# Transformer block: gated FFNs, token mixers, split-precision and seven-product matmuls

A Trainium2 kernel in Tile, and a series of changes to it. Each change is traced through the code, then its result is given.

The kernel keeps the hidden state in eight SBUF tiles `h` and runs FFN and mixing stages over it; each fp32 operand of `proj` and `times` is split into an F32R `hi` and `lo`, and TensorE adds three products per block into a PSUM bank. In `ffn_seven`, `modulate_full` writes the normalised input into four `u_full` tiles, `eight_pair` multiplies a pair of 128-wide column blocks directly, and `seven_pair` makes a pair from seven block products, whose operand differences `Seven` keeps in `self.sums`. Its weights arrive by DMA on the sync queue, accumulating DMAs on the gpsimd queue form weight sums, ScalarE does copies and activations, and VectorE does sums and subtractions. Finished pairs sit in tags `mh` and `ml` until `proj`, with the weights from `down_tiles`, has read them for their contribution to `h`. Semaphores and slot releases come from the tracked accesses to each tile; a tag's slots are handed out in the code order of first writes.

## The inputs

The reference program's inputs, by name, type and shape:

~~~text
x: float32 [1, 512, 1024]
c: float32 [1, 1024]
w_ada: float32 [1, 1024, 9216]
b_ada: float32 [1, 9216]
norm1_g: float32 [1, 1024]
ffn1_w_gu: float32 [1, 1024, 5632]
ffn1_w_down: float32 [1, 2816, 1024]
norm2_g: float32 [1, 1024]
w_mix_in: float32 [1, 1024, 5120]
b_merge: float32 [1, 2, 1024]
conv_w: float32 [1, 3, 512]
w_conv_out: float32 [1, 512, 1024]
w_attn_out: float32 [1, 512, 1024]
w_out: float32 [1, 1024, 1024]
norm3_g: float32 [1, 1024]
ffn2_w_gu: float32 [1, 1024, 5632]
ffn2_w_down: float32 [1, 2816, 1024]
final_g: float32 [1024]
p_2: float32 [1, 1, 512, 256]
norm_mix_g_2: float32 [1, 1024]
w_in_2: float32 [1, 1024, 7184]
b_f_2: float32 [1, 16]
gmlp_ln_g_2: float32 [1, 1024]
gmlp_ln_b_2: float32 [1, 1024]
gmlp_w_s_2: float32 [1, 8, 128, 128]
gmlp_b_s_2: float32 [1, 8, 128]
w_branch_a_2: float32 [1, 1024, 1024]
w_branch_b_2: float32 [1, 1024, 1024]
w_out_2: float32 [1, 1024, 1024]
norm_ffn_g_2: float32 [1, 1024]
w_up_2: float32 [1, 1024, 5632]
conv_w_2: float32 [1, 3, 5632]
conv_b_2: float32 [1, 5632]
w_down_2: float32 [1, 2816, 1024]
norm_ple_g_2: float32 [1, 1024]
w_ple_2: float32 [1, 256, 1024]
w_ple_gate_2: float32 [1, 1024, 1024]
norm_final_g_2: float32 [1024]
~~~

## The kernel

This version passes the check below. Parts that the changes do not touch are left out, as marked.

~~~python
from contextlib import ExitStack, nullcontext
import concourse.bass as bass
import concourse.tile as tile
from concourse import mybir
from concourse.masks import make_identity
from concourse._compat import with_exitstack
F32 = mybir.dt.float32
F32R = mybir.dt.float32r
AF = mybir.ActivationFunctionType
ALU = mybir.AluOpType
P = 128
D = 1024
S = 512
KT = D // P
NB = S // P
FF = 2816
NF = FF // P
EPS = 1e-6
NEG = -1e30
@with_exitstack
def kernel_body(
    ctx: ExitStack, tc: tile.TileContext,
# ... lines 23 to 27 left out
):
    nc = tc.nc
    PSUM = bass.MemoryType.PSUM
    const = ctx.enter_context(tc.tile_pool(name="const", bufs=1))
    wp = ctx.enter_context(tc.tile_pool(name="wp", bufs=2))
    hp = ctx.enter_context(tc.tile_pool(name="hp", bufs=1))
    up = ctx.enter_context(tc.tile_pool(name="up", bufs=KT))
    sp = ctx.enter_context(tc.tile_pool(name="sp", bufs=2))
    ps = ctx.enter_context(tc.tile_pool(name="ps", bufs=4, space=PSUM))
    dr = ctx.enter_context(tc.tile_pool(name="dr", bufs=1, space=bass.MemoryType.DRAM))
    def mm_bank(shape=(P, S)):
        return ps.tile(list(shape), F32, tag="mm", name="mm_ps", bufs=3)
    def z_bank(shape=(P, S)):
        return ps.tile(list(shape), F32, tag="z", name="z_ps")
    def o_bank():
        return ps.tile([P, S], F32, tag="po", name="po_ps", bufs=1)
    ident = const.tile([P, P], F32, name="ident")
    make_identity(nc, ident)
    ones_col = const.tile([P, 1], F32, name="ones_col")
    nc.gpsimd.memset(ones_col, 1.0)
    mhalf = const.tile([P, NB], F32, name="mhalf")
    nc.gpsimd.memset(mhalf, -0.5)
    cols_a = const.tile([P, 88], F32, name="cols_a")
    cols_b = const.tile([P, 120], F32, name="cols_b")
    cols_c = const.tile([P, 132], F32, name="cols_c")
    modc = const.tile([P, 72], F32, name="modc")
    gmod_t = const.tile([P, 3, KT], F32, name="gmod")
    gate_t = const.tile([P, 3, KT], F32, name="gate")
    csil = const.tile([P, KT], F32, name="csil")
    gcomb = const.tile([P, KT], F32, name="gcomb")
    sel = const.tile([P, 1], F32, name="sel_col")
# ... lines 59 to 61 left out
    def set_tables(name):
        tc.keep_in_program_order(nc.scalar.preload_act_table_set(name))
    def row(ap, n):
        return ap.rearrange("(r f) -> r f", f=P)[0:n]
    with tc.tile_pool(name="stage", bufs=1) as stage:
        st_a = stage.tile([88, P], F32, name="st_a")
        st_b = stage.tile([120, P], F32, name="st_b")
        st_c = stage.tile([66, 2, P], F32, name="st_c")
        xs = stage.tile([P, NB, D], F32, name="xs")
        junk = stage.tile([P, D], F32, name="junk")
        ssx = stage.tile([P, NB], F32, name="ssx")
# ... lines 73 to 79 left out
        def raw_tile():
            return wp.tile([P, 8 * 256], F32, tag="raw", name="w_raw")
        def load_w(src, kt, n):
            raw = raw_tile()
            v = raw[:, 0:kt * n].rearrange("p (k n) -> p k n", n=n)
            nc.sync.dma_start(out=v, in_=src.rearrange("(k p) n -> p k n", p=P))
            return raw
        def load_pair(src_a, src_b, kt, n):
            raw = raw_tile()
            v = raw[:, 0:kt * 2 * n].rearrange("p (k two n) -> p k two n", two=2, n=n)
            nc.sync.dma_start(out=v[:, :, 0, :], in_=src_a.rearrange("(k p) n -> p k n", p=P))
            nc.sync.dma_start(out=v[:, :, 1, :], in_=src_b.rearrange("(k p) n -> p k n", p=P))
            return raw
        def load_stack(src_a, src_b, n):
            raw = raw_tile()
            v = raw.rearrange("p (k n) -> p k n", n=n)
            kt = src_a.shape[0] // P
            nc.sync.dma_start(out=v[:, 0:kt, :], in_=src_a.rearrange("(k p) n -> p k n", p=P))
            nc.sync.dma_start(out=v[:, kt:2 * kt, :],
                              in_=src_b.rearrange("(k p) n -> p k n", p=P))
            return raw
        def split_w(src, hi=None, lo=None):
            if hi is None:
                shape = [P, src.shape[1], src.shape[2]]
                hi, lo = (
                    wp.tile([P, 8 * P], F32R, tag=tag, name=tag, bufs=4)[
                        :, 0:shape[1] * shape[2]].rearrange("p (k n) -> p k n", n=shape[2])
                    for tag in ("whi", "wlo"))
            nc.scalar.activation(out=hi, in_=src, func=AF.Copy)
            nc.vector.tensor_tensor(out=lo, in0=src, in1=hi.bitcast(F32), op=ALU.subtract)
            return hi, lo
        def by_feature(raw, kt=KT):
            v = raw[:, 0:kt * 256].rearrange("p (k n) -> p k n", n=256)
            return [split_w(v[:, :, r * P:(r + 1) * P]) for r in range(2)]
        def by_row(raw, kt, n):
            v = raw[:, 0:kt * n].rearrange("p (k n) -> p k n", n=n)
            step = 8 * P // n
            out = []
            for k0 in range(0, kt, step):
                hi, lo = split_w(v[:, k0:k0 + step, :])
                out += [(hi[:, k, :], lo[:, k, :]) for k in range(step)]
            return out
        def by_row_wide(src):
            out = []
            for k0 in range(0, KT, 4):
                out += by_row(load_w(src[P * k0:P * (k0 + 4), :], 4, S), 4, S)
            return out
        def proj(acc, w, u, k0=0, cols=slice(0, S)):
            whi, wlo = w
            n = len(u)
            for k in range(n):
                uhi, ulo = u[k]
                a = whi[:, k0 + k, :]
                b = wlo[:, k0 + k, :]
                nc.tensor.matmul(acc, lhsT=a, rhs=uhi[:, cols], start=k == 0, stop=False)
                nc.tensor.matmul(acc, lhsT=a, rhs=ulo[:, cols], start=False, stop=False)
                nc.tensor.matmul(acc, lhsT=b, rhs=uhi[:, cols], start=False, stop=k == n - 1)
# ... lines 137 to 147 left out
        def split_act(src, pool, tag, bufs=None):
            kw = {} if bufs is None else {"bufs": bufs}
            hi = pool.tile([P, S], F32R, tag=tag + "h", name=tag + "_hi", **kw)
            lo = pool.tile([P, S], F32R, tag=tag + "l", name=tag + "_lo", **kw)
            nc.scalar.activation(out=hi, in_=src, func=AF.Copy)
            nc.vector.tensor_tensor(out=lo, in0=src, in1=hi.bitcast(F32), op=ALU.subtract)
            return hi, lo
        ada_acc = [None]
        def ada_chunk(g, pool):
            q = g % 4
            v = pool.tile([P, KT, 256], F32, tag="adaw", name="ada_w")
            nc.sync.dma_start(out=v, in_=w_ada[0][:, 256 * g:256 * (g + 1)].rearrange(
                "(k p) n -> p k n", p=P))
            if q == 0:
                ada_acc[0] = pool.tile([P, 4, 256], F32, tag="ada", name="ada_acc", bufs=1)
# ... lines 163 to 176 left out
            rows = pool.tile([P, 256], F32, tag="arow", name="ada_rows", bufs=1)
# ... lines 178 to 182 left out
            ada_end(pa[:, 0:2, :, 0].rearrange("p r q -> p q r"), 2 * (g - 3), 8)
        def ada_end(pa, f0, n):
            m = modc[:, f0:f0 + n]
            if n == 8:
# ... lines 187 to 200 left out
        def shift(sub, j):
            f = (sub * 3) * KT + j
            return modc[:, f:f + 1]
        def gmod(sub, j):
            return gmod_t[:, sub, j:j + 1]
        def gate(sub, j):
            return gate_t[:, sub, j:j + 1]
        h = [hp.tile([P, S], F32, name=f"h{j}") for j in range(KT)]
        ALL = slice(0, S)
        HALVES = (slice(0, S // 2), slice(S // 2, S))
        last_pow = [None]
        def inv_of(ss):
            n = ss.shape[1]
            v = sp.tile([P, NB], F32, tag="var", name="var")[:, 0:n]
            nc.vector.tensor_scalar(out=v, in0=ss, scalar1=1.0 / D, scalar2=EPS, op0=ALU.mult,
                                    op1=ALU.add)
            inv = sp.tile([P, NB], F32, tag="inv", name="inv", bufs=4)[:, 0:n]
            last_pow[0] = nc.gpsimd.tensor_tensor(out=inv, in0=v, in1=mhalf[:, 0:n], op=ALU.pow)
            return inv
        def bcast(inv, bank):
            pb = bank()
            for m in range(inv.shape[1]):
                nc.tensor.matmul(pb[:, m * P:(m + 1) * P],
                                 lhsT=inv[:, m:m + 1].to_broadcast([P, P]), rhs=ident,
                                 start=True, stop=True)
            return pb
        class Stat:
            def __init__(self):
                self.acc = sp.tile([P, S], F32, tag="acc", name="acc", bufs=2)
            def add(self, j, cols=ALL, scale=1.0):
                if j == 0:
                    nc.scalar.activation(out=self.acc[:, cols], in_=h[j][:, cols], func=AF.Square,
                                         scale=scale)
                    return
                sq = sp.tile([P, S], F32, tag="wk", name="sq")
                nc.scalar.activation(out=sq[:, cols], in_=h[j][:, cols], func=AF.Square,
                                     scale=scale)
                nc.vector.tensor_add(out=self.acc[:, cols], in0=self.acc[:, cols],
                                     in1=sq[:, cols])
            def total(self, cols=ALL):
                pv = z_bank()
                m0 = cols.start // P
                n = cols.stop // P - m0
                for m in range(n):
                    self.last = nc.tensor.matmul(
                        pv[:, m:m + 1], lhsT=self.acc[:, (m0 + m) * P:(m0 + m + 1) * P],
                        rhs=ones_col, start=True, stop=True)
                return pv[:, 0:n]
        def new_u():
            return [tuple(up.tile([P, S], F32R, tag=tag, name=tag) for tag in ("uh", "ul"))
                    for _ in range(KT)]
        def modulate(sub, u, pb, cols=ALL):
            for j in range(KT):
                hi, lo = (t[:, cols] for t in u[j])
                t = sp.tile([P, S], F32, tag="wk", name="ut")[:, cols]
# ... lines 256 to 262 left out
        def behind(nxt, j, cols):
            if nxt is None or j < KT - 1 or cols.start == 0:
                return nullcontext()
            return tc.issue_after(nxt.st.last.ins)
        class Modulated:
            def __init__(self, sub):
                self.sub = sub
                self.st = Stat()
                self.pieces = []
            def add(self, j, cols):
                self.st.add(j, cols)
                if j == KT - 1:
                    pb = bcast(inv_of(self.st.total(cols)), z_bank if self.pieces else o_bank)
                    self.pieces.append((pb, cols))
            def operand(self):
                u = new_u()
                for pb, cols in self.pieces:
                    modulate(self.sub, u, pb, cols)
                return u
        def down_tiles(src, kt, by_halves=True):
            pieces = {}
            steps = [(j, ALL) for j in range(KT)]
            if by_halves:
                steps = steps[:6] + [(j, cols) for cols in HALVES for j in range(6, KT)]
            for j, cols in steps:
                q = j // 2
                if q not in pieces:
                    pieces[q] = by_feature(load_w(src[:, 256 * q:256 * (q + 1)], kt, 256), kt)
                yield j, cols, pieces[q][j % 2]
        def scaled(j, g, u=None, cols=ALL):
            if u is None:
                u = tuple(up.tile([P, S], F32R, tag=tag, name=tag) for tag in ("uh", "ul"))
            hi, lo = (t[:, cols] for t in u)
            nc.scalar.activation(out=hi, in_=h[j][:, cols], func=AF.Copy, scale=g[:, j:j + 1])
            nc.vector.scalar_tensor_tensor(out=lo, in0=h[j][:, cols], scalar=g[:, j:j + 1],
                                           in1=hi.bitcast(F32), op0=ALU.mult, op1=ALU.subtract)
            return u
        ple_d = dr.tile([P, NB, D], F32, name="ple_d")
        pin = stage.tile([P, NB, 256], F32, name="pin")
# ... lines 302 to 310 left out
        ple = stage.tile([P, NB, D], F32, name="ple")
        def embed(m):
            for hf in range(2):
                pe = mm_bank()
                proj_tok(pe, w, pT, m * P, hf * S, S)
                nc.scalar.activation(out=ple[:, m, hf * S:(hf + 1) * S], in_=pe, func=AF.Copy)
# ... lines 317 to 338 left out
        for half in range(2):
# ... lines 340 to 343 left out
            for kind in range(2):
                c0 = kind * D + 512 * half
                pr = z_bank()
                for kk in range(2):
                    wa = stage.tile([P, 4, 512], F32, tag="wa", name="wa", bufs=4)
# ... lines 349 to 357 left out
                rows = stage.tile([P, 512], F32, tag="rows", name="rows", bufs=2)
# ... lines 359 to 375 left out
        modulate(0, u, bcast(inv0, o_bank))
        tc.keep_in_program_order(nc.sync.dma_start(out=ple_d, in_=ple))
        pt = z_bank()
        nc.tensor.transpose(pt[:, 0:120], st_b, ident[0:120, 0:120])
        nc.vector.tensor_copy(out=cols_b, in_=pt[:, 0:120])
        nc.vector.tensor_mul(out=gcomb, in0=g_fin, in1=g_mix)
        pt = z_bank()
        for q in range(2):
# ... lines 384 to 388 left out
    def ffn_first(u, w_gu, w_down, sub, on_final, nxt=None, side=None, early=()):
        with tc.tile_pool(name=f"ffn{sub}", bufs=2) as fp:
            for pi, (f0, f1) in enumerate(parts):
                ms = []
                for f in range(f0, f1):
                    if f < len(early):
                        raw = early[f]
                    else:
                        raw = load_pair(w_gu[:, f * P:(f + 1) * P],
                                        w_gu[:, FF + f * P:FF + (f + 1) * P], KT, P)
# ... lines 399 to 403 left out
                    sg = fp.tile([P, S], F32, tag="sg", name="sg")
                    nc.scalar.activation(out=sg, in_=pg, func=AF.Silu)
                    m = fp.tile([P, S], F32, tag="m", name="m")
                    nc.vector.tensor_mul(out=m, in0=sg, in1=pu)
                    ms.append(split_act(m, fp, "m", 14))
                    if side is not None:
                        side(f, fp)
                kt = f1 - f0
                last = pi == len(parts) - 1
                for j, cols, w in down_tiles(w_down[f0 * P:f1 * P], kt, last):
                    pd = mm_bank()[:, 0:cols.stop - cols.start]
                    with behind(nxt, j, cols):
                        proj(pd, w, ms, cols=cols)
                    nc.vector.scalar_tensor_tensor(out=h[j][:, cols], in0=pd,
                                                   scalar=gate(sub, j), in1=h[j][:, cols],
                                                   op0=ALU.mult, op1=ALU.add)
                    if last:
                        on_final(j, cols)
    H1, H2 = HALVES
    HK = KT // 2
    class Seven:
        def __init__(self, pool):
            self.pool = pool
            self.sums = []
        def operand(self, u, full, tag):
            self.u = u
            self.raw = [self.pool.tile([P, 4, 256], F32, tag=tag, name="usum")
                        for _ in range(HK)]
            self.full = full
        def steps(self):
            for k in range(HK):
                t = self.raw[k]
                b11, b12 = self.full[k][:, H1], self.full[k][:, H2]
                b21, b22 = self.full[k + HK][:, H1], self.full[k + HK][:, H2]
                nc.vector.tensor_sub(out=t[:, 0], in0=b11, in1=b12)
                nc.vector.tensor_sub(out=t[:, 2], in0=b12, in1=b22)
                nc.vector.tensor_sub(out=t[:, 1], in0=t[:, 2], in1=b11)
                nc.vector.tensor_add(out=t[:, 3], in0=t[:, 1], in1=b21)
                hi, lo = (self.pool.tile([P, 4, 256], F32R, tag=tag, name=tag, bufs=HK)
                          for tag in ("uth", "utl"))
                nc.scalar.activation(out=hi, in_=t, func=AF.Copy)
                nc.vector.tensor_tensor(out=lo, in0=t, in1=hi.bitcast(F32), op=ALU.subtract)
                self.sums.append((hi, lo))
        def times(self, acc, w, block, start):
            whi, wlo = w
            first = None
            for r in range(2):
                a = acc[:, r * 256:(r + 1) * 256]
                rows = slice(r * P, (r + 1) * P)
                for k in range(HK):
                    uhi, ulo = block(k)
                    last = k == HK - 1
                    with nullcontext() if first is None else tc.issue_after(first.ins):
                        i = nc.tensor.matmul(a, lhsT=whi[:, k, rows], rhs=uhi,
                                             start=start and first is None, stop=False,
                                             skip_group_check=True)
                        if first is None:
                            first = i
                        nc.tensor.matmul(a, lhsT=whi[:, k, rows], rhs=ulo, start=False,
                                         stop=False, skip_group_check=True)
                        nc.tensor.matmul(a, lhsT=wlo[:, k, rows], rhs=uhi, start=False,
                                         stop=last, skip_group_check=True)
        def plain(self, k0, cols):
            return lambda k: tuple(t[:, cols] for t in self.u[k0 + k])
        def diff(self, i):
            return lambda k: tuple(t[:, i, :] for t in self.sums[k])
        def ev(self):
            return self.pool.tile([P, S], F32, tag="ev", name="ev", bufs=5)
        def load(self, a1, a2):
            def block(out, src):
                nc.sync.dma_start(out=out, in_=src.rearrange("(k p) n -> p k n", p=P))
            half = D // 2
            w11, w21, s1 = (self.pool.tile([P, HK, 256], F32, tag="ra", name="w_sum", bufs=6)
                            for _ in range(3))
            raw = raw_tile()
            w12, w22 = (raw[:, i * 1024:(i + 1) * 1024].rearrange("p (k n) -> p k n", n=256)
                        for i in range(2))
            block(s1, a2[0:half])
            block(w22, a2[half:D])
            block(w11, a1[0:half])
            block(w21, a2[0:half])
            block(w12, a1[half:D])
            return w11, w12, w21, w22, s1
        def run(self, weights, upper, lower):
            w11, w12, w21, w22, s1 = weights
            def add(to, of):
                nc.gpsimd.dma_start(out=to, in_=of, accum_op=ALU.add)
            def copy(acc):
                v = self.ev()
                nc.scalar.activation(out=v, in_=acc, func=AF.Copy)
                return v
            add(s1, w22)
            add(w21, w11)
            q5 = split_w(s1)
            add(s1, w11)
            cc = z_bank()
            self.times(cc, q5, self.diff(0), True)
            v5 = copy(cc)
            q7 = split_w(w21)
            cd = z_bank()
            self.times(cd, q7, self.diff(2), True)
            v7 = copy(cd)
            p1 = split_w(w11)
            ca = z_bank()
            self.times(ca, p1, self.plain(0, H1), True)
            v1 = copy(ca)
            q6 = split_w(s1)
            add(s1, w12)
            cb = z_bank()
            self.times(cb, q6, self.diff(1), True)
            nc.vector.tensor_add(out=v1, in0=v1, in1=cb)
            p2 = split_w(w12)
            self.times(ca, p2, self.plain(HK, H1), False)
            upper(ca, 0)
            nc.vector.tensor_add(out=v5, in0=v5, in1=v1)
            nc.vector.tensor_sub(out=v7, in0=v7, in1=v5)
            q4 = split_w(w22)
            self.times(cd, q4, self.diff(3), False)
            q3 = split_w(s1)
            self.times(cc, q3, self.plain(HK, H2), False)
            nc.vector.tensor_add(out=v5, in0=cc, in1=v1)
            upper(v5, 1)
            lower(v7, 1)
            nc.vector.tensor_sub(out=v1, in0=cd, in1=v1)
            lower(v1, 0)
    def modulate_full(sub, u, full, pb, cols):
        for j in range(KT):
            hi, lo = (t[:, cols] for t in u[j])
            t = sp.tile([P, S], F32, tag="wk", name="ut")[:, cols]
            nc.vector.scalar_tensor_tensor(out=t, in0=h[j][:, cols], scalar=gmod(sub, j),
                                           in1=pb[:, 0:cols.stop - cols.start],
                                           op0=ALU.mult, op1=ALU.mult)
            nc.scalar.activation(out=hi, in_=t, func=AF.Identity, bias=shift(sub, j))
            nc.scalar.activation(out=full[j][:, cols], in_=t, func=AF.Identity,
                                 bias=shift(sub, j))
            nc.vector.tensor_tensor(out=lo, in0=full[j][:, cols], in1=hi.bitcast(F32),
                                    op=ALU.subtract)
    def ffn_seven(nxt, w_gu, w_down, sub, on_final):
        with tc.tile_pool(name=f"ffn{sub}", bufs=4) as fp:
            u = new_u()
            full = []
            for _ in range(HK):
                t = fp.tile([P, 2, S], F32, tag="mh", name="u_full")
                full += [t[:, 0], t[:, 1]]
            for pb, cols in nxt.pieces:
                modulate_full(sub, u, full, pb, cols)
            seven = Seven(fp)
            def split_m(m, hi, lo):
                nc.scalar.activation(out=hi, in_=m, func=AF.Copy)
                nc.vector.tensor_tensor(out=lo, in0=m, in1=hi.bitcast(F32), op=ALU.subtract)
            def m_pair():
                return tuple(fp.tile([P, 2, S], F32R, tag=tag, name=name)
                             for tag, name in (("mh", "m_hi"), ("ml", "m_lo")))
            def eight_pair(f0):
                made = []
                for r in range(2):
                    f = f0 + r
                    wg, wu = by_feature(load_pair(w_gu[:, f * P:(f + 1) * P],
                                                  w_gu[:, FF + f * P:FF + (f + 1) * P], KT, P))
                    for cols in HALVES if f == 0 else (ALL,):
                        n = cols.stop - cols.start
                        pg = mm_bank()[:, 0:n]
                        proj(pg, wg, u, cols=cols)
                        pu = mm_bank()[:, 0:n]
                        proj(pu, wu, u, cols=cols)
                        sg = seven.ev()[:, 0:n]
                        nc.scalar.activation(out=sg, in_=pg, func=AF.Silu)
                        nc.vector.tensor_mul(out=sg, in0=sg, in1=pu)
                        made.append((sg, r, cols))
                    if r == 0:
                        if f == 0:
                            seven.steps()
                        pair = m_pair()
                    for sg, r, cols in made:
                        split_m(sg, *(t[:, r, cols] for t in pair))
                    made = []
                return pair
            def seven_pair(f0):
                pair = m_pair()
                cols = slice(f0 * P, (f0 + 2) * P)
                weights = seven.load(w_gu[:, cols], w_gu[:, FF + f0 * P:FF + (f0 + 2) * P])
                sg = {}
                def upper(src, half):
                    sg[half] = src if half else seven.ev()
                    nc.scalar.activation(out=sg[half], in_=src, func=AF.Silu)
                def lower(src, half):
                    nc.vector.tensor_mul(out=src, in0=src, in1=sg[half])
                    split_m(src.rearrange("p (r s) -> p r s", r=2),
                            *(t[:, :, HALVES[half]] for t in pair))
                seven.run(weights, upper, lower)
                return pair
            bounds = ((0, 6), (6, 12), (12, 18), (18, 22))
            seven.operand(u, full, "ml")
            pairs = [eight_pair(0), eight_pair(2)]
            for f0, f1 in bounds:
                last = f1 == NF
                for f in range(max(f0 + 2, 4), min(f1 + 2, NF), 2):
                    pairs.append(seven_pair(f))
                kt = f1 - f0
                ms = [tuple(t[:, r, :] for t in pair) for pair in pairs[:kt // 2]
                      for r in range(2)]
                del pairs[:kt // 2]
                for j, cols, w in down_tiles(w_down[f0 * P:f1 * P], kt, last):
                    pd = mm_bank()[:, 0:cols.stop - cols.start]
                    proj(pd, w, ms, cols=cols)
                    nc.vector.scalar_tensor_tensor(out=h[j][:, cols], in0=pd,
                                                   scalar=gate(sub, j), in1=h[j][:, cols],
                                                   op0=ALU.mult, op1=ALU.add)
                    if last:
                        on_final(j, cols)
    ada_left = list(range(8, 36))
    def side_ada(f, fp):
        for _ in range(2 if f < 6 else 1):
            if ada_left:
                ada_chunk(ada_left.pop(0), fp)
    nxt = Modulated(1)
    ffn_first(u, ffn1_w_gu[0], ffn1_w_down[0], 0, nxt.add, nxt, side_ada, early)
    u = nxt.operand()
    set_tables("natural_log_exp_and_others")
    wm = w_mix_in[0]
    CW = 512
    with ExitStack() as mx:
        mp = mx.enter_context(tc.tile_pool(name="mix", bufs=2))
        kp = mx.enter_context(tc.tile_pool(name="mixk", bufs=1))
        negtri = kp.tile([P, P], F32R, name="negtri")
        negones = kp.tile([P, P], F32R, name="negones")
        mask_lt = kp.tile([P, P], F32, name="mask_lt")
        neg_ge = kp.tile([P, P], F32, name="neg_ge")
        tmp = kp.tile([P, P], F32, name="tmpc")
        with tc.issue_after(last_pow[0].ins):
# ... lines 634 to 644 left out
            zero = kp.tile([P, P], F32, name="zero")
            nc.gpsimd.memset(zero, 0.0)
            s_last = [tuple(kp.tile([P, 2 * P], F32R, name=f"s_last{hd}{part}")
                            for part in range(2)) for hd in range(2)]
            for pair in s_last:
                for t in pair:
                    nc.vector.tensor_copy(out=t[:, 0:P], in_=zero)
        ob = [None] * 4
        cv = [None] * 4
        with tc.tile_pool(name="conv", bufs=2) as cp, tc.tile_pool(name="att", bufs=2) as ap:
            vt = ap.tile([P, NB, CW], F32, name="vt", bufs=1)
# ... lines 656 to 661 left out
            def project(jp):
                raw = load_pair(wm[:, 1536 + jp * P:1536 + (jp + 1) * P],
                                wm[:, 2048 + jp * P:2048 + (jp + 1) * P], KT, P)
                wq, wk = by_feature(raw)
                pq = mm_bank()
                proj(pq, wq, u)
                pk = mm_bank()
                proj(pk, wk, u)
                cuts[jp] = stack_qk(nc, ap, pq, pk, 0.125, 4)
            def attend(jp):
# ... lines 672 to 674 left out
                for i in range(NB - 1, -1, -1):
                    for hd in range(2):
                        W = S - i * P
# ... lines 678 to 685 left out
                        e = ap.tile([P, S], F32, tag="e", name="e", bufs=3)[:, 0:W]
# ... lines 687 to 694 left out
                        else:
                            s_hi = ap.tile([P, W], F32R, tag=f"sh{i}{hd}", name="s_hi", bufs=1)
                            s_lo = ap.tile([P, W], F32R, tag=f"sl{i}{hd}", name="s_lo", bufs=1)
# ... lines 698 to 709 left out
                        a = ap.tile([P, W], F32, tag=f"a{i}{hd}", name="a_t", bufs=1)
# ... lines 711 to 719 left out
                ob[jp] = mp.tile([P, S], F32, tag="o", name="o", bufs=4)
                nc.vector.tensor_copy(out=ob[jp], in_=po)
            taps = {}
            def conv_step(n):
# ... lines 724 to 726 left out
                for r in range(2):
# ... lines 728 to 730 left out
                    if seg == 0:
                        cc = cp.tile([P, S], F32, tag="cc", name="cc")
                        nc.scalar.activation(out=cc, in_=pc, func=AF.Copy)
                        taps[r] = cc
                    elif seg == 1:
                        vp = cp.tile([P, S + 2], F32, tag="vp", name="vp")
                        nc.gpsimd.memset(vp[:, 0:2], 0.0)
                        nc.vector.tensor_mul(out=vp[:, 2:S + 2], in0=taps[r], in1=pc)
                        y = mp.tile([P, S], F32, tag="y", name="y", bufs=4)
                        wt = [cols_b[:, 16 + 4 * k + j:17 + 4 * k + j] for k in range(3)]
                        nc.scalar.activation(out=y, in_=vp[:, 0:S], func=AF.Copy, scale=wt[0])
                        for k in (1, 2):
                            nc.vector.scalar_tensor_tensor(out=y, in0=vp[:, k:k + S],
                                                           scalar=wt[k], in1=y,
                                                           op0=ALU.mult, op1=ALU.add)
                        taps[r] = y
                    else:
                        nc.vector.tensor_mul(out=taps[r], in0=taps[r], in1=pc)
                        cv[j] = taps[r]
            project(0)
            steps = iter(range(6))
            for jp in range(4):
                if jp < 3:
                    project(jp + 1)
                attend(jp)
                for _ in range((1, 1, 2, 2)[jp]):
                    conv_step(next(steps))
        with tc.tile_pool(name="mrg", bufs=2) as gp:
            cv = [split_act(t, gp, "cv", 4) for t in cv]
            ob = [split_act(t, gp, "o", 4) for t in ob]
            mg = []
            for q in range(4):
# ... lines 763 to 765 left out
                for r in range(2):
# ... lines 767 to 771 left out
                    for br, src in ((0, cv), (1, ob)):
                        pg = mm_bank()
                        proj(pg, w[br], u)
                        sg = gp.tile([P, S], F32, tag="sg", name="sg")
# ... lines 776 to 780 left out
                        if br == 0:
                            tot = sg
                        else:
                            nc.vector.tensor_add(out=sg, in0=sg, in1=tot)
                            mg.append(split_act(sg, gp, "mg", KT))
            nxt = Modulated(2)
            for j, cols, w in down_tiles(w_out[0], KT):
# ... lines 788 to 790 left out
                nc.vector.scalar_tensor_tensor(out=h[j][:, cols], in0=pd, scalar=gate(1, j),
                                               in1=h[j][:, cols], op0=ALU.mult, op1=ALU.add)
                nxt.add(j, cols)
    wi = w_in_2[0]
    O_V, O_Q, O_K, O_F, O_G = 4096, 2048, 3072, 5120, 5136
    wfg = const.tile([P, KT, 32], F32, name="wfg")
    tc.keep_in_program_order(nc.sync.dma_start(
        out=wfg[:, :, 0:16], in_=wi[:, O_F:O_F + 16].rearrange("(k p) n -> p k n", p=P)))
    nc.gpsimd.memset(wfg[:, :, 16:32], 0.0)
    for k in range(KT):
        nc.gpsimd.tensor_scalar(out=wfg[:, k, 0:16], in0=wfg[:, k, 0:16],
                                scalar1=gcomb[:, k:k + 1], scalar2=None, op0=ALU.mult)
    sel16 = const.tile([P, 16], F32, name="sel16")
# ... lines 804 to 809 left out
    def end_of_first(j, cols):
        st1.add(j, cols)
        st2.add(j, cols, g_fin[:, j:j + 1])
        if u2[j] is None:
            u2[j] = tuple(up.tile([P, S], F32R, tag=tag, name=tag) for tag in ("uh", "ul"))
        scaled(j, gcomb, u2[j], cols)
    ffn_seven(nxt, ffn2_w_gu[0], ffn2_w_down[0], 2, end_of_first)
    u = u2
    def bcast_sb(inv, pool):
        pb = bcast(inv, o_bank)
        t = pool.tile([P, S], F32, tag="invb", name="invb", bufs=1)
        nc.scalar.activation(out=t, in_=pb, func=AF.Copy)
        return t
    set_tables("natural_log_exp_and_others")
    with ExitStack() as mx:
        with ExitStack() as ax:
            mp = mx.enter_context(tc.tile_pool(name="mix2", bufs=1, side="right"))
            m1 = [mp.tile([P, S], F32, name=f"m1_{j}") for j in range(KT)]
            zv0 = mp.tile([P, NB, 256], F32, name="zv0")
            op = ax.enter_context(tc.tile_pool(name="o2", bufs=5))
            ob = []
            with tc.tile_pool(name="att2", bufs=2) as ap:
# ... lines 832 to 834 left out
                def value_weights(q):
                    for _ in range(2):
                        vts.append(op.tile([P, NB, 256], F32, tag="vo", name="vt"))
                    return by_row_wide(wi[:, O_V + S * q:O_V + S * (q + 1)])
                def value(q, m, w):
                    pvs[m] = mm_bank()
                    proj_tok(pvs[m], w, u, m * P, 0, S)
                def value_out(q, m):
                    pv = pvs.pop(m)
                    for r in range(2):
                        nc.scalar.activation(out=vts[2 * q + r][:, m, :],
                                             in_=pv[:, 256 * r:256 * (r + 1)],
                                             func=AF.Copy, scale=invt[:, m:m + 1])
                w = value_weights(0)
                for m in range(2):
                    value(0, m, w)
                v1 = sp.tile([P, NB], F32, tag="var", name="v1")
                nc.vector.tensor_scalar(out=v1, in0=st1.total(), scalar1=1.0 / D, scalar2=EPS,
                                        op0=ALU.mult, op1=ALU.add)
                vt2 = sp.tile([P, NB], F32, tag="ss2", name="vt2")
                nc.vector.tensor_scalar(out=vt2, in0=v1, scalar1=EPS, scalar2=None, op0=ALU.mult)
                nc.vector.scalar_tensor_tensor(out=vt2, in0=st2.total(), scalar=1.0 / D, in1=vt2,
                                               op0=ALU.mult, op1=ALU.add)
                invt = const.tile([P, NB], F32, name="invt")
                nc.gpsimd.tensor_tensor(out=invt, in0=vt2, in1=mhalf, op=ALU.pow)
                inv1 = sp.tile([P, NB], F32, tag="inv", name="inv1", bufs=4)
# ... lines 861 to 866 left out
                fg = kp.tile([P, S], F32, tag="q32", name="fg", bufs=1)
# ... lines 868 to 879 left out
                mge = kp.tile([P, 1, P], F32, name="mge", bufs=1)
# ... lines 881 to 884 left out
                triu = kp.tile([P, P], F32, name="triu", bufs=1)
                ones = kp.tile([P, P], F32, name="ones", bufs=1)
# ... lines 887 to 890 left out
                bfb = kp.tile([P, 16], F32, name="bfb", bufs=1)
                nc.gpsimd.dma_start(out=bfb, in_=b_f_2[0:1, :].to_broadcast([P, 16]))
                fl = kp.tile([P, NB, 16], F32, name="fl", bufs=1)
# ... lines 894 to 897 left out
                lf = kp.tile([P, NB, 16], F32, name="lf", bufs=1)
# ... lines 899 to 917 left out
                cum = kp.tile([P, NB, 16], F32, name="cum", bufs=1)
# ... lines 919 to 925 left out
                cumt = kp.tile([16, S], F32, name="cumt", bufs=1)
                nc.vector.tensor_copy(out=cumt, in_=pct[0:16, :])
                cum_d = dr.tile([16, S], F32, name="cum_d")
# ... lines 929 to 931 left out
                def project(jp):
# ... lines 933 to 937 left out
                    q32 = ap.tile([P, S], F32, tag="q32", name="q32", bufs=1)
# ... lines 939 to 941 left out
                    k32 = ap.tile([P, S], F32, tag="k32", name="k32", bufs=1)
                    nc.vector.tensor_mul(out=k32, in0=pk, in1=invb)
                    parts_of[jp] = stack_qk(nc, ap, q32, k32, -0.125, 4)
                def scores(head):
                    qs, k1, k2 = (t[head % 2] for t in parts_of[head // 2])
                    cb = ap.tile([P, S], F32, tag="cb", name="cb")
                    nc.gpsimd.dma_start(out=cb, in_=cum_d[head:head + 1, :].to_broadcast([P, S]))
                    cm = ap.tile([P, NB, P], F32, tag="cm", name="cm")
# ... lines 950 to 952 left out
                    low = ap.tile([P, NB], F32, tag="low", name="low")
                    off = ap.tile([P, NB], F32, tag="off", name="off")
                    sms = ap.tile([P, NB], F32, tag="sms", name="sms")
                    for i in range(NB):
                        W = (i + 1) * P
                        N = max(W, 256)
# ... lines 959 to 963 left out
                        sc = ap.tile([P, W], F32, tag=f"sc{i}", name="sc")
# ... lines 965 to 974 left out
                    peak = ap.tile([P, NB], F32, tag="peak", name="peak")
# ... lines 976 to 982 left out
                def weigh(head, probs, sms):
# ... lines 984 to 993 left out
                    for b in range(NB):
                        px = z_bank()
                        W = S - b * P
# ... lines 997 to 999 left out
                        pT = ap.tile([P, W], F32, tag=f"pT{b}", name="pT", bufs=1)
# ... lines 1001 to 1009 left out
                    if jp % 2 == 0:
                        outs["o"] = op.tile([P, 2, S], F32, tag="vo", name="o")
# ... lines 1012 to 1022 left out
                def gate_b(j):
                    if j % 2 == 0:
                        gw[0] = by_feature(load_w(wi[:, O_G + D + P * j:O_G + D + P * (j + 2)],
                                                  KT, 256))
                    pg = mm_bank()
                    proj(pg, gw[0][j % 2], u)
                    nc.vector.tensor_mul(out=m1[j], in0=pg, in1=invb)
# ... lines 1030 to 1034 left out
            vp = vx.enter_context(tc.tile_pool(name="gv2", bufs=2, side="right"))
            wsr = vp.tile([P, 8, P], F32, tag="big", bufs=1, name="wsr")
            nc.gpsimd.dma_start(out=wsr, in_=gmlp_w_s_2[0].rearrange("g t s -> t g s"))
            wsT = vp.tile([P, 8, P], F32, name="wsT", bufs=1)
# ... lines 1039 to 1044 left out
            lng = vp.tile([P, D], F32, tag="big", bufs=1, name="lng")
            nc.gpsimd.dma_start(out=lng, in_=gmlp_ln_g_2[0:1, :].to_broadcast([P, D]))
            zv = vp.tile([P, NB, D], F32, name="zv", bufs=1)
# ... lines 1048 to 1058 left out
            mv = vp.tile([P, NB, 2], F32, name="mv", bufs=1)
            var = vp.tile([P, NB], F32, name="lvar", bufs=1)
            rstd = vp.tile([P, NB], F32, name="rstd", bufs=1)
            for m in range(NB):
# ... lines 1063 to 1066 left out
                bs = vp.tile([P, 2, 6], F32, tag="bs", name="bs")
# ... lines 1068 to 1078 left out
            lnb = vp.tile([P, D], F32, tag="big", bufs=1, name="lnb")
# ... lines 1080 to 1082 left out
            with tc.tile_pool(name="mb2", bufs=2) as gp:
# ... lines 1084 to 1093 left out
        with ExitStack() as gx:
            agp = gx.enter_context(tc.tile_pool(name="ga2", bufs=8))
            av = []
            with tc.tile_pool(name="gm2", bufs=2) as gp:
                bsb = gp.tile([P, 8, P], F32, name="bsb", bufs=1)
# ... lines 1099 to 1101 left out
                for q in range(4):
                    w = by_feature(load_w(wi[:, 256 * q:256 * (q + 1)], KT, 256))
                    for r in range(2):
# ... lines 1105 to 1107 left out
                        zu = gp.tile([P, S], F32, tag="zu", name="zu")
# ... lines 1109 to 1114 left out
                        mixed = gp.tile([P, NB, P], F32, tag="mixed", name="mixed")
# ... lines 1116 to 1121 left out
            mgp = gx.enter_context(tc.tile_pool(name="mg2", bufs=8))
            with tc.tile_pool(name="ma2", bufs=2) as gp:
                mg = []
                for q in range(4):
# ... lines 1126 to 1129 left out
                    for r in range(2):
# ... lines 1131 to 1133 left out
                        sg = gp.tile([P, S], F32, tag="sg", name="sg")
# ... lines 1135 to 1156 left out
    def end_of_ffn(j, cols):
        st.add(j, cols)
        un[j] = scaled(j, g_ple, un[j], cols)
    with tc.tile_pool(name="ffnb", bufs=2) as fp:
        wu = w_up_2[0]
        for pi, (f0, f1) in enumerate(parts):
            ms = []
            for f in range(f0, f1):
# ... lines 1165 to 1168 left out
                for br in range(2):
                    pu = mm_bank()
                    proj(pu, w[br], u)
                    xp = fp.tile([P, S + 2], F32, tag="xp", name="xp")
# ... lines 1173 to 1175 left out
                    y = fp.tile([P, S], F32, tag=f"y{br}", name="y")
# ... lines 1177 to 1197 left out
    with tc.tile_pool(name="fin", bufs=2) as fp:
        pl = fp.tile([P, NB, D], F32, name="pl", bufs=1)
        nc.gpsimd.dma_start(out=pl, in_=ple_d)
        gfb = fp.tile([P, D], F32, name="gfb", bufs=1)
        nc.gpsimd.dma_start(
            out=gfb, in_=norm_final_g_2.rearrange("(o n) -> o n", o=1).to_broadcast([P, D]))
        xt = fp.tile([P, NB, D], F32, name="xt", bufs=1)
        ss = fp.tile([P, NB, 4], F32, name="ss", bufs=1)
        sums = fp.tile([P, NB], F32, name="sums", bufs=1)
        for q in range(4):
            cs = slice(256 * q, 256 * (q + 1))
            w = by_row(load_w(w_ple_gate_2[0][:, cs], KT, 256), KT, 256)
            for m in range(NB):
# ... lines 1211 to 1220 left out
                sg = fp.tile([P, 256], F32, tag="sg", name="sg", bufs=4)
# ... lines 1222 to 1224 left out
                sq = fp.tile([P, 256], F32, tag="sq", name="sq")
# ... lines 1226 to 1236 left out
                iv = fp.tile([P, 1], F32, tag="iv", name="iv")
# ... lines 1238 to 1249 left out
def stack_qk(nc, pool, q, k, scale, bufs=4):
    qs, k1, k2 = [], [], []
    for hd in range(2):
        own = slice(64 * hd, 64 * hd + 64)
        oth = slice(64 - 64 * hd, 128 - 64 * hd)
        a = pool.tile([P, S], F32R, tag="qs", name="qs", bufs=bufs)
# ... lines 1256 to 1258 left out
        b = pool.tile([P, S], F32R, tag="k1", name="k1", bufs=bufs)
        d = pool.tile([P, S], F32R, tag="k2", name="k2", bufs=bufs)
# ... lines 1261 to 1269 left out
_INS = ['x', 'c', 'w_ada', 'b_ada', 'norm1_g', 'ffn1_w_gu', 'ffn1_w_down', 'norm2_g', 'w_mix_in',
# ... lines 1271 to 1275 left out
_OUTS = [((1, 512, 1024), 'float32')]
def kernel(**inputs):
# ... lines 1278 to 1284 left out
    for name in _INS:
        a = _np.ascontiguousarray(inputs[name])
        arrays[f"in_{name}_dram"] = a
        args.append(nc.dram_tensor(f"in_{name}_dram", a.shape, _mybir.dt.from_np(a.dtype), kind="ExternalInput").ap())
    for i, (shape, dtype) in enumerate(_OUTS):
        dt = _mybir.dt.from_np(_np.dtype(dtype))
        args.append(nc.dram_tensor(f"out_{i}_dram", shape, dt, kind="ExternalOutput").ap())
# ... lines 1292 to 1297 left out
~~~

## The check

Each version is built for the chip and then run in the instruction-level simulator with its race detector on. The run must end, and the outputs must be finite and agree with the reference within bounds. A version can fail by a data race (a PSUM bank conflict among them), a semaphore race, a deadlock, NaN or inf, wrong values, a read of memory that it has not written, or a refusal by the build. The simulator fills memory that was never written with NaN and refuses most reads of bytes that still belong to an earlier tile. Tile gives a tile its slot at its first write; tiles of one tag take their slots in the order in which the code first writes them, while other ready work may be reordered; a deadlock over slots is found when the kernel is built.

## Change 1, to the kernel above

~~~diff
--- before.py
+++ after.py
@@ -594,10 +594,10 @@
                 return pair
             bounds = ((0, 6), (6, 12), (12, 18), (18, 22))
             seven.operand(u, full, "ml")
-            pairs = [eight_pair(0), eight_pair(2)]
+            pairs = [eight_pair(0)]
             for f0, f1 in bounds:
                 last = f1 == NF
-                for f in range(max(f0 + 2, 4), min(f1 + 2, NF), 2):
+                for f in range(f0 + 2, min(f1 + 2, NF), 2):
                     pairs.append(seven_pair(f))
                 kt = f1 - f0
                 ms = [tuple(t[:, r, :] for t in pair) for pair in pairs[:kt // 2]
~~~

The change drops `eight_pair(2)`, so only the first pair takes the direct path and the pair at 2 is made by `seven_pair` in the loop over `bounds`. Two things are to be checked: whether `pairs` still holds every pair once and in order when each `ms` slices it, and whether all HK entries of `self.sums` are written before the first `seven_pair` reads them through `diff`.

The loop runs `range(f0 + 2, min(f1 + 2, NF), 2)` with NF = 22. For (0, 6) it appends 2, 4, 6; for (6, 12) it appends 8, 10, 12; for (12, 18) it appends 14, 16, 18; for (18, 22) only 20. Behind `eight_pair(0)` these are the eleven even starts from 0 to 20, each once and ascending. `kt // 2` is 3, 3, 3 and 2, and `del pairs[:kt // 2]` drops what `ms` took, so the slices are 0–4, 6–10, 12–16 and 18–20. Never more than four pairs are live, which matches four slots each of `mh` and `ml`.

`eight_pair(0)` meets `if f == 0:` at r = 0 and calls `seven.steps()`, which appends HK = 4 entries. That call stands in the code ahead of `seven_pair(2)`, and `diff` indexes k = 0 to 3 only, so each matmul has a tracked wait on the `hi` and `lo` it reads. Four `uth` and four `utl` tiles fill exactly four slots each. The same call makes the last accesses of `full` and `self.raw` before `split_m` first writes `m_hi` and `m_lo`.

Verdict: it passes the check.

Result: the version passed the check.

## Change 2, on top of change 1

~~~diff
--- before.py
+++ after.py
@@ -430,20 +430,22 @@
             self.raw = [self.pool.tile([P, 4, 256], F32, tag=tag, name="usum")
                         for _ in range(HK)]
             self.full = full
-        def steps(self):
-            for k in range(HK):
-                t = self.raw[k]
-                b11, b12 = self.full[k][:, H1], self.full[k][:, H2]
-                b21, b22 = self.full[k + HK][:, H1], self.full[k + HK][:, H2]
-                nc.vector.tensor_sub(out=t[:, 0], in0=b11, in1=b12)
-                nc.vector.tensor_sub(out=t[:, 2], in0=b12, in1=b22)
-                nc.vector.tensor_sub(out=t[:, 1], in0=t[:, 2], in1=b11)
-                nc.vector.tensor_add(out=t[:, 3], in0=t[:, 1], in1=b21)
-                hi, lo = (self.pool.tile([P, 4, 256], F32R, tag=tag, name=tag, bufs=HK)
-                          for tag in ("uth", "utl"))
-                nc.scalar.activation(out=hi, in_=t, func=AF.Copy)
-                nc.vector.tensor_tensor(out=lo, in0=t, in1=hi.bitcast(F32), op=ALU.subtract)
-                self.sums.append((hi, lo))
+        def step(self):
+            k = len(self.sums)
+            if k == HK:
+                return
+            t = self.raw[k]
+            b11, b12 = self.full[k][:, H1], self.full[k][:, H2]
+            b21, b22 = self.full[k + HK][:, H1], self.full[k + HK][:, H2]
+            nc.vector.tensor_sub(out=t[:, 0], in0=b11, in1=b12)
+            nc.vector.tensor_sub(out=t[:, 2], in0=b12, in1=b22)
+            nc.vector.tensor_sub(out=t[:, 1], in0=t[:, 2], in1=b11)
+            nc.vector.tensor_add(out=t[:, 3], in0=t[:, 1], in1=b21)
+            hi, lo = (self.pool.tile([P, 4, 256], F32R, tag=tag, name=tag, bufs=HK)
+                      for tag in ("uth", "utl"))
+            nc.scalar.activation(out=hi, in_=t, func=AF.Copy)
+            nc.vector.tensor_tensor(out=lo, in0=t, in1=hi.bitcast(F32), op=ALU.subtract)
+            self.sums.append((hi, lo))
         def times(self, acc, w, block, start):
             whi, wlo = w
             first = None
@@ -468,12 +470,12 @@
         def diff(self, i):
             return lambda k: tuple(t[:, i, :] for t in self.sums[k])
         def ev(self):
-            return self.pool.tile([P, S], F32, tag="ev", name="ev", bufs=5)
+            return self.pool.tile([P, S], F32, tag="ev", name="ev", bufs=6)
         def load(self, a1, a2):
             def block(out, src):
                 nc.sync.dma_start(out=out, in_=src.rearrange("(k p) n -> p k n", p=P))
             half = D // 2
-            w11, w21, s1 = (self.pool.tile([P, HK, 256], F32, tag="ra", name="w_sum", bufs=6)
+            w11, w21, s1 = (self.pool.tile([P, HK, 256], F32, tag="ra", name="w_sum", bufs=5)
                             for _ in range(3))
             raw = raw_tile()
             w12, w22 = (raw[:, i * 1024:(i + 1) * 1024].rearrange("p (k n) -> p k n", n=256)
@@ -555,12 +557,12 @@
                 return tuple(fp.tile([P, 2, S], F32R, tag=tag, name=name)
                              for tag, name in (("mh", "m_hi"), ("ml", "m_lo")))
             def eight_pair(f0):
-                made = []
+                pair = m_pair()
                 for r in range(2):
                     f = f0 + r
                     wg, wu = by_feature(load_pair(w_gu[:, f * P:(f + 1) * P],
                                                   w_gu[:, FF + f * P:FF + (f + 1) * P], KT, P))
-                    for cols in HALVES if f == 0 else (ALL,):
+                    for cols in (ALL,) if r else HALVES:
                         n = cols.stop - cols.start
                         pg = mm_bank()[:, 0:n]
                         proj(pg, wg, u, cols=cols)
@@ -569,14 +571,9 @@
                         sg = seven.ev()[:, 0:n]
                         nc.scalar.activation(out=sg, in_=pg, func=AF.Silu)
                         nc.vector.tensor_mul(out=sg, in0=sg, in1=pu)
-                        made.append((sg, r, cols))
-                    if r == 0:
-                        if f == 0:
-                            seven.steps()
-                        pair = m_pair()
-                    for sg, r, cols in made:
+                        for _ in range(2 if cols == HALVES[1] else 1):
+                            seven.step()
                         split_m(sg, *(t[:, r, cols] for t in pair))
-                    made = []
                 return pair
             def seven_pair(f0):
                 pair = m_pair()
@@ -793,13 +790,14 @@
                 nxt.add(j, cols)
     wi = w_in_2[0]
     O_V, O_Q, O_K, O_F, O_G = 4096, 2048, 3072, 5120, 5136
+    wf = const.tile([P, KT, 16], F32, name="wf")
+    tc.keep_in_program_order(nc.sync.dma_start(
+        out=wf, in_=wi[:, O_F:O_F + 16].rearrange("(k p) n -> p k n", p=P)))
     wfg = const.tile([P, KT, 32], F32, name="wfg")
-    tc.keep_in_program_order(nc.sync.dma_start(
-        out=wfg[:, :, 0:16], in_=wi[:, O_F:O_F + 16].rearrange("(k p) n -> p k n", p=P)))
-    nc.gpsimd.memset(wfg[:, :, 16:32], 0.0)
+    nc.gpsimd.memset(wfg, 0.0)
     for k in range(KT):
-        nc.gpsimd.tensor_scalar(out=wfg[:, k, 0:16], in0=wfg[:, k, 0:16],
-                                scalar1=gcomb[:, k:k + 1], scalar2=None, op0=ALU.mult)
+        nc.gpsimd.tensor_scalar(out=wfg[:, k, 0:16], in0=wf[:, k, :], scalar1=gcomb[:, k:k + 1],
+                                scalar2=None, op0=ALU.mult)
     sel16 = const.tile([P, 16], F32, name="sel16")
     nc.vector.tensor_add(out=sel16, in0=ident[:, 0:16], in1=ident[:, 32:48])
     nc.vector.tensor_add(out=sel16, in0=sel16, in1=ident[:, 64:80])
~~~

The change splits `steps` into single `step` calls placed before each `split_m`, resizes `ev` and `ra`, and loads the gate weights through a new tile `wf`. Two things are to be checked: whether the first `m_hi` and `m_lo` can get `mh` and `ml` slots without waiting on a later `step` that waits on them, and whether `self.sums` is full before `diff` reads it.

Tag `mh` has four slots, and the four `u_full` tiles hold them. `full[0]` and `full[1]` lie in the first tile, `full[4]` and `full[5]` in the third. `step` k reads `full[k]` and `full[k + HK]`, so the first and third tiles are last read at k = 1, the others at k = 3. In the first half only k = 0 stands before `split_m`, so `m_hi` must wait for k = 1.

The step k = 1 opens with `nc.vector.tensor_sub(out=t[:, 0], in0=b11, in1=b12)`, the first write of the second `usum`, tag `ml`. The code order of first writes in `ml` is first `usum`, `m_lo`, second `usum`. The first write of `m_lo` is the subtraction in `split_m`, which reads `m_hi`. So `m_hi` waits for k = 1, k = 1 waits its turn behind `m_lo`, and `m_lo` waits for `m_hi`. At least three `ml` slots are free; the order closes the circle.

The calls count 1 + 2 + 1 = 4 ahead of `seven_pair(2)`, so `self.sums` has its HK entries on paper, but three of those steps never run. The build deadlocks.

Verdict: it deadlocks.

Result: the version deadlocked.

~~~text
DeadlockException: Deadlock detected!
Tile w_raw_6813 (needed by I-6815, InstDMACopy from kernel.py::476) is waiting for a slot of tag 'raw' of pool 'wp' (bufs=2); all of that tag's slots are held by w_raw_6343, w_raw_6578.
Tile m_hi_6117 (needed by I-6191, InstActivation from kernel.py::554) is waiting for a slot of tag 'mh' of pool 'ffn2' (bufs=4); all of that tag's slots are held by u_full_6029, u_full_6030, u_full_6031, u_full_6032.
Tile w_sum_6810 (needed by I-6816, InstDMACopy from kernel.py::476) is waiting for a slot of tag 'ra' of pool 'ffn2' (bufs=5); all of that tag's slots are held by w_sum_6342, w_sum_6575, w_sum_6576, w_sum_6577, w_sum_6812.
[cut]
~~~

## Change 3, on top of change 1

~~~diff
--- before.py
+++ after.py
@@ -468,12 +468,12 @@
         def diff(self, i):
             return lambda k: tuple(t[:, i, :] for t in self.sums[k])
         def ev(self):
-            return self.pool.tile([P, S], F32, tag="ev", name="ev", bufs=5)
+            return self.pool.tile([P, S], F32, tag="ev", name="ev", bufs=6)
         def load(self, a1, a2):
             def block(out, src):
                 nc.sync.dma_start(out=out, in_=src.rearrange("(k p) n -> p k n", p=P))
             half = D // 2
-            w11, w21, s1 = (self.pool.tile([P, HK, 256], F32, tag="ra", name="w_sum", bufs=6)
+            w11, w21, s1 = (self.pool.tile([P, HK, 256], F32, tag="ra", name="w_sum", bufs=5)
                             for _ in range(3))
             raw = raw_tile()
             w12, w22 = (raw[:, i * 1024:(i + 1) * 1024].rearrange("p (k n) -> p k n", n=256)
@@ -560,7 +560,7 @@
                     f = f0 + r
                     wg, wu = by_feature(load_pair(w_gu[:, f * P:(f + 1) * P],
                                                   w_gu[:, FF + f * P:FF + (f + 1) * P], KT, P))
-                    for cols in HALVES if f == 0 else (ALL,):
+                    for cols in (ALL,) if r else HALVES:
                         n = cols.stop - cols.start
                         pg = mm_bank()[:, 0:n]
                         proj(pg, wg, u, cols=cols)
@@ -571,8 +571,7 @@
                         nc.vector.tensor_mul(out=sg, in0=sg, in1=pu)
                         made.append((sg, r, cols))
                     if r == 0:
-                        if f == 0:
-                            seven.steps()
+                        seven.steps()
                         pair = m_pair()
                     for sg, r, cols in made:
                         split_m(sg, *(t[:, r, cols] for t in pair))
@@ -793,13 +792,14 @@
                 nxt.add(j, cols)
     wi = w_in_2[0]
     O_V, O_Q, O_K, O_F, O_G = 4096, 2048, 3072, 5120, 5136
+    wf = const.tile([P, KT, 16], F32, name="wf")
+    tc.keep_in_program_order(nc.sync.dma_start(
+        out=wf, in_=wi[:, O_F:O_F + 16].rearrange("(k p) n -> p k n", p=P)))
     wfg = const.tile([P, KT, 32], F32, name="wfg")
-    tc.keep_in_program_order(nc.sync.dma_start(
-        out=wfg[:, :, 0:16], in_=wi[:, O_F:O_F + 16].rearrange("(k p) n -> p k n", p=P)))
-    nc.gpsimd.memset(wfg[:, :, 16:32], 0.0)
+    nc.gpsimd.memset(wfg, 0.0)
     for k in range(KT):
-        nc.gpsimd.tensor_scalar(out=wfg[:, k, 0:16], in0=wfg[:, k, 0:16],
-                                scalar1=gcomb[:, k:k + 1], scalar2=None, op0=ALU.mult)
+        nc.gpsimd.tensor_scalar(out=wfg[:, k, 0:16], in0=wf[:, k, :], scalar1=gcomb[:, k:k + 1],
+                                scalar2=None, op0=ALU.mult)
     sel16 = const.tile([P, 16], F32, name="sel16")
     nc.vector.tensor_add(out=sel16, in0=ident[:, 0:16], in1=ident[:, 32:48])
     nc.vector.tensor_add(out=sel16, in0=sel16, in1=ident[:, 64:80])
~~~

The change resizes `ev` to six buffers and `ra` to five, removes the `f == 0` conditions in `eight_pair`, and loads the gate weights through a new tile `wf`. Two things are to be checked: whether five `ra` slots let each `load` proceed without waiting on work that depends on it, and whether `seven.steps()` still runs exactly once.

`load` first writes its `ra` tiles in the order `s1`, `w11`, `w21`. All their later accesses, the `add` calls and the `split_w` calls, stand in the `run` of the same `seven_pair`, ahead of the next `load` in the code. With five slots the next pair takes two at once, and its `w21` waits for a tile of the pair before. That release needs the earlier pair's own loads, splits and matmuls, none of which reads anything of the later `load`, so the wait points backwards only. `ev` needs four tiles per `run` (`v5`, `v7`, `v1` and one `sg`) and has six.

`eight_pair` is called once, with f0 = 0. Its `r == 0` branch is entered once, with f = 0, so `seven.steps()` runs once and fills four `uth` and four `utl` slots. `(ALL,) if r else HALVES` gives the same halves as in the version it starts from.

The space also fits in `ffn_seven`: `ev` adds 2048 bytes per partition, `ra` gives back 4096, and `wf` takes 8 × 16 × 4 = 512. The `memset` of `wfg` and the scaling write are ordered by tracking.

Verdict: it passes the check.

Result: the version passed the check.

## Change 4, on top of change 3

~~~diff
--- before.py
+++ after.py
@@ -425,16 +425,12 @@
         def __init__(self, pool):
             self.pool = pool
             self.sums = []
-        def operand(self, u, full, tag):
+        def operand(self, u, full):
             self.u = u
-            self.raw = [self.pool.tile([P, 4, 256], F32, tag=tag, name="usum")
-                        for _ in range(HK)]
-            self.full = full
-        def steps(self):
             for k in range(HK):
-                t = self.raw[k]
-                b11, b12 = self.full[k][:, H1], self.full[k][:, H2]
-                b21, b22 = self.full[k + HK][:, H1], self.full[k + HK][:, H2]
+                t = self.pool.tile([P, 4, 256], F32, tag="ra", name="usum", bufs=5)
+                b11, b12 = full[k][:, H1], full[k][:, H2]
+                b21, b22 = full[k + HK][:, H1], full[k + HK][:, H2]
                 nc.vector.tensor_sub(out=t[:, 0], in0=b11, in1=b12)
                 nc.vector.tensor_sub(out=t[:, 2], in0=b12, in1=b22)
                 nc.vector.tensor_sub(out=t[:, 1], in0=t[:, 2], in1=b11)
@@ -555,7 +551,7 @@
                 return tuple(fp.tile([P, 2, S], F32R, tag=tag, name=name)
                              for tag, name in (("mh", "m_hi"), ("ml", "m_lo")))
             def eight_pair(f0):
-                made = []
+                pair = m_pair()
                 for r in range(2):
                     f = f0 + r
                     wg, wu = by_feature(load_pair(w_gu[:, f * P:(f + 1) * P],
@@ -569,13 +565,7 @@
                         sg = seven.ev()[:, 0:n]
                         nc.scalar.activation(out=sg, in_=pg, func=AF.Silu)
                         nc.vector.tensor_mul(out=sg, in0=sg, in1=pu)
-                        made.append((sg, r, cols))
-                    if r == 0:
-                        seven.steps()
-                        pair = m_pair()
-                    for sg, r, cols in made:
                         split_m(sg, *(t[:, r, cols] for t in pair))
-                    made = []
                 return pair
             def seven_pair(f0):
                 pair = m_pair()
@@ -592,8 +582,8 @@
                 seven.run(weights, upper, lower)
                 return pair
             bounds = ((0, 6), (6, 12), (12, 18), (18, 22))
-            seven.operand(u, full, "ml")
             pairs = [eight_pair(0)]
+            seven.operand(u, full)
             for f0, f1 in bounds:
                 last = f1 == NF
                 for f in range(f0 + 2, min(f1 + 2, NF), 2):
~~~

The change moves the `usum` tiles to tag `ra`, builds the sums in `operand` after `eight_pair(0)`, and splits each product at once. Two things are to be checked: whether the `operand` reads that free the `mh` slot for the first `m_hi` can run ahead of that write, and whether the `usum` tiles release their `ra` slots in time for `load`.

The four `u_full` tiles fill the four `mh` slots, and `split_m` in `eight_pair(0)`, the first writer of `m_hi`, stands ahead of `seven.operand(u, full)`, the last reader of `full`. The instructions in `operand` read `full`, which `modulate_full` has written, and write `usum`, `uth` and `utl`. The four `usum` are the first tiles of `ra`; `uth` and `utl` have four slots for four tiles and no other writer. Nothing there reads `m_hi`, `m_lo` or `sg`, and no tag queues it behind them. It is ready work while `m_hi` waits for a slot, so it may be taken first. After k = 1 the first and third `u_full` tiles are free, after k = 3 all four. `ml` now holds only `m_lo` tiles.

In `ra` the order of first writes is four `usum`, then `s1`, `w11`, `w21`. `s1` takes the fifth slot; the other two wait for `usum` tiles, whose last read is the `lo` subtraction of their own k, which needs no `load`. Later loads hold three tiles of five, all released by their own `run`.

Verdict: it passes the check.

Result: the version passed the check.

## Change 5, on top of change 3

~~~diff
--- before.py
+++ after.py
@@ -593,10 +593,10 @@
                 return pair
             bounds = ((0, 6), (6, 12), (12, 18), (18, 22))
             seven.operand(u, full, "ml")
-            pairs = [eight_pair(0)]
+            pairs = [eight_pair(0), eight_pair(2)]
             for f0, f1 in bounds:
                 last = f1 == NF
-                for f in range(f0 + 2, min(f1 + 2, NF), 2):
+                for f in range(max(f0 + 2, 4), min(f1 + 2, NF), 2):
                     pairs.append(seven_pair(f))
                 kt = f1 - f0
                 ms = [tuple(t[:, r, :] for t in pair) for pair in pairs[:kt // 2]
~~~

The change makes the pair at 2 with `eight_pair` again and starts the first `seven_pair` at 4. Two things are to be checked: whether every `uth` and `utl` tile that `seven.steps()` writes can get one of the HK slots before the `seven_pair` reads, and whether `self.raw` and `full` have had their last access when `m_lo` and `m_hi` need the `ml` and `mh` slots.

`eight_pair` calls `seven.steps()` at r = 0 without a condition, so calling it with 0 and 2 makes eight `uth` tiles for HK = 4 slots. `diff` uses `self.sums[k]` for k = 0 to 3, the first four, and all nine `seven_pair` calls from 4 to 20 read them. The fifth `uth` therefore waits for the reads of the last pair.

The second `steps` also writes and reads `self.raw` again. Its subtractions need no `uth` slot, so `full` is freed and `m_hi` gets its slot. Its `hi` copies read the `usum` tiles and wait for `uth`, so four `usum` keep all four `ml` slots and the first `m_lo` waits.

Without `m_lo`, no `split_m` finishes. The two `eight_pair` calls make three `sg` tiles each, which hold all six `ev` slots. `copy(cc)` in `seven_pair(4)` finds no `ev`, so `cc`, `cd`, `ca` and `cb` keep the four `z` banks. The next pair gets no bank, its `diff` reads never run, and the first `uth` tiles stay held. The circle is closed.

Verdict: it deadlocks.

Result: the version deadlocked.

~~~text
DeadlockException: Deadlock detected!
Tile uth_6459 (needed by I-6461, InstActivation from kernel.py::444) is waiting for a slot of tag 'uth' (without tag= or offset=, a tile's tag is its name) of pool 'ffn2' (bufs=4); all of that tag's slots are held by uth_6238, uth_6246, uth_6254, uth_6262.
Tile m_lo_6267 (needed by I-6269, InstTensorTensor from kernel.py::553) is waiting for a slot of tag 'ml' of pool 'ffn2' (bufs=4); all of that tag's slots are held by usum_6113, usum_6114, usum_6115, usum_6116.
Tile ev_6602 (needed by I-6603, InstActivation from kernel.py::493) is waiting for a slot of tag 'ev' (without tag= or offset=, a tile's tag is its name) of pool 'ffn2' (bufs=6); all of that tag's slots are held by ev_6178, ev_6231, ev_6333, ev_6399, ev_6452, ev_6554.
[cut]
~~~

## Change 6, on top of change 3

~~~diff
--- before.py
+++ after.py
@@ -792,14 +792,13 @@
                 nxt.add(j, cols)
     wi = w_in_2[0]
     O_V, O_Q, O_K, O_F, O_G = 4096, 2048, 3072, 5120, 5136
-    wf = const.tile([P, KT, 16], F32, name="wf")
+    wfg = const.tile([P, KT, 32], F32, name="wfg")
     tc.keep_in_program_order(nc.sync.dma_start(
-        out=wf, in_=wi[:, O_F:O_F + 16].rearrange("(k p) n -> p k n", p=P)))
-    wfg = const.tile([P, KT, 32], F32, name="wfg")
-    nc.gpsimd.memset(wfg, 0.0)
+        out=wfg[:, :, 0:16], in_=wi[:, O_F:O_F + 16].rearrange("(k p) n -> p k n", p=P)))
+    nc.gpsimd.memset(wfg[:, :, 16:32], 0.0)
     for k in range(KT):
-        nc.gpsimd.tensor_scalar(out=wfg[:, k, 0:16], in0=wf[:, k, :], scalar1=gcomb[:, k:k + 1],
-                                scalar2=None, op0=ALU.mult)
+        nc.gpsimd.tensor_scalar(out=wfg[:, k, 0:16], in0=wfg[:, k, 0:16],
+                                scalar1=gcomb[:, k:k + 1], scalar2=None, op0=ALU.mult)
     sel16 = const.tile([P, 16], F32, name="sel16")
     nc.vector.tensor_add(out=sel16, in0=ident[:, 0:16], in1=ident[:, 32:48])
     nc.vector.tensor_add(out=sel16, in0=sel16, in1=ident[:, 64:80])
~~~

The change removes the tile `wf`, loads the gate weights straight into the first 16 columns of `wfg`, zeroes only the other 16, and scales in place. Two things are to be checked: whether each in-place `tensor_scalar` on `wfg` runs after the DMA into those columns has landed, and whether the DMA and the memset together write every column of `wfg` that is later read.

The DMA on the sync queue writes `wfg[:, :, 0:16]`, and each `nc.gpsimd.tensor_scalar` has `in0=wfg[:, k, 0:16]`, a slice of those bytes. The tracked read-after-write makes gpsimd wait on the DMA's semaphore; the Trainium skill's page "DMA: Bandwidth & Descriptors" says that the full count of 16 means all data has landed. Input and output name the same elements in the same order, and the eight values of k touch disjoint slices, so no scaled value is scaled again. `gcomb` is written by `nc.vector.tensor_mul(out=gcomb, in0=g_fin, in1=g_mix)`, and the read of `gcomb[:, k:k + 1]` is tracked too.

The DMA's source is 16 columns from `O_F`, viewed as `p k n`, and covers columns 0 to 15 for all KT = 8 values of k. `nc.gpsimd.memset(wfg[:, :, 16:32], 0.0)` covers columns 16 to 31 for the same eight. Together that is 32 of 32 columns, and the two ranges are disjoint, so their mutual order is free. Dropping `wf` returns 512 bytes per partition to SBUF and leaves every slot count in `ffn2` alone.

Verdict: it passes the check.

Result: the version passed the check.

## Change 7, to the kernel above

~~~diff
--- before.py
+++ after.py
@@ -571,8 +571,7 @@
                         nc.vector.tensor_mul(out=sg, in0=sg, in1=pu)
                         made.append((sg, r, cols))
                     if r == 0:
-                        if f == 0:
-                            seven.steps()
+                        seven.steps()
                         pair = m_pair()
                     for sg, r, cols in made:
                         split_m(sg, *(t[:, r, cols] for t in pair))
~~~

The change removes the condition `f == 0` from the call of `seven.steps()`, so that every `eight_pair` call makes it. Two things are to be checked: whether `self.raw` and `full` have had their last access when the first `m_lo` and `m_hi` need `ml` and `mh` slots, and whether HK slots of `uth` and `utl` suffice for all tiles written before the `diff` reads.

`pairs = [eight_pair(0), eight_pair(2)]` now reaches `seven.steps()` twice, and the second call accesses the same `self.raw` and `full`. Its subtractions read `full`, write `usum` and need no other slot, so the `u_full` tiles are freed and `m_hi` gets an `mh` slot. Its `hi` copies and `lo` subtractions are the last reads of the four `usum`, which fill the four `ml` slots. The first `m_lo`, written in `eight_pair(0)`, waits for those reads.

The second call needs four more `uth` tiles while the first four fill the HK = 4 slots. `diff` reads those first four in every `seven_pair` from 4 to 20, nine in all, so the fifth `uth` waits for the last of them.

Those pairs cannot finish. With `m_lo` missing, the 3 + 2 `sg` tiles of the two `eight_pair` calls keep all five `ev` slots. `copy(cc)` in `seven_pair(4)` gets none, its `cc`, `cd`, `ca` and `cb` keep the four `z` banks, and `seven_pair(6)` has no bank for its `diff` reads. `uth` waits on `diff`, `diff` on `z`, `z` on `ev`, `ev` on `m_lo`, `m_lo` on `usum`, `usum` on `uth`.

Verdict: it deadlocks.

Result: the version deadlocked.

~~~text
DeadlockException: Deadlock detected!
Tile uth_6405 (needed by I-6407, InstActivation from kernel.py::444) is waiting for a slot of tag 'uth' (without tag= or offset=, a tile's tag is its name) of pool 'ffn2' (bufs=4); all of that tag's slots are held by uth_6237, uth_6245, uth_6253, uth_6261.
Tile m_lo_6266 (needed by I-6268, InstTensorTensor from kernel.py::553) is waiting for a slot of tag 'ml' of pool 'ffn2' (bufs=4); all of that tag's slots are held by usum_6112, usum_6113, usum_6114, usum_6115.
Tile ev_6546 (needed by I-6547, InstActivation from kernel.py::493) is waiting for a slot of tag 'ev' (without tag= or offset=, a tile's tag is its name) of pool 'ffn2' (bufs=5); all of that tag's slots are held by ev_6177, ev_6230, ev_6332, ev_6398, ev_6498.
[cut]
~~~
